# A change to a kernel

A Trainium2 kernel in raw Bass. Each change is traced through the code before it is run; then its result is given, and at the end why.

## The inputs

From the reference program:

~~~python
D_MODEL = 1024
BATCH = 1
SEQ = 256
DEPTH = 1
CONV_WIDTH = 512
CONV_K = 3
N_HEADS = 8
HEAD_DIM = 64
V_DIM = 2 * HEAD_DIM
ATTN_QK = N_HEADS * 2 * HEAD_DIM
ATTN_V = N_HEADS * V_DIM
Q_BLOCK = 128
N_BUCKETS = 32
MAX_DISTANCE = 128
N_EXPERTS = 32
TOP_K = 4
D_EXPERT = D_MODEL
SWIGLU_ALPHA = 1.702
SWIGLU_LIMIT = 7.0
MOE_BLOCK = 256
D_IN = 3 * CONV_WIDTH + 2 * ATTN_QK + ATTN_V + 2 * D_MODEL
EPS = 1e-6
kernel_name = "hybrid_conv_diffattn_moe_adaln_block"
_drawn_inputs = setup_inputs
def setup_inputs(seed: int = 0) -> dict:
    key = jax.random.key(seed)
    ks = jax.random.split(key, 32)
    f32 = jnp.float32
    L = DEPTH
    def nrm(k, shape, scale):
        return jax.random.normal(k, shape, f32) * scale
    return {
        'x': nrm(ks[0], (BATCH, SEQ, D_MODEL), 1.0),
        'c': nrm(ks[1], (BATCH, D_MODEL), 1.0),
        'w_ada': nrm(ks[2], (L, D_MODEL, 6 * D_MODEL), 0.5 * D_MODEL ** -0.5),
        'b_ada': nrm(ks[3], (L, 6 * D_MODEL), 0.02),
        'norm1_g': 1.0 + nrm(ks[4], (L, D_MODEL), 0.02),
        'norm2_g': 1.0 + nrm(ks[5], (L, D_MODEL), 0.02),
        'w_in': nrm(ks[6], (L, D_MODEL, D_IN), D_MODEL ** -0.5),
        'conv_w': nrm(ks[7], (L, CONV_K, CONV_WIDTH), CONV_K ** -0.5),
        'conv_b': nrm(ks[8], (L, CONV_WIDTH), 0.02),
        'w_out_conv': nrm(ks[9], (L, CONV_WIDTH, D_MODEL), CONV_WIDTH ** -0.5),
        'lambda_q1': nrm(ks[10], (L, HEAD_DIM), 0.1),
        'lambda_k1': nrm(ks[11], (L, HEAD_DIM), 0.1),
        'lambda_q2': nrm(ks[12], (L, HEAD_DIM), 0.1),
        'lambda_k2': nrm(ks[13], (L, HEAD_DIM), 0.1),
        'subln_g': 1.0 + nrm(ks[14], (L, V_DIM), 0.02),
        'w_o_attn': nrm(ks[15], (L, ATTN_V, D_MODEL), ATTN_V ** -0.5),
        'w_merge': nrm(ks[16], (L, D_MODEL, D_MODEL), D_MODEL ** -0.5),
        'w_router': nrm(ks[17], (L, D_MODEL, N_EXPERTS), D_MODEL ** -0.5),
        'b_router': nrm(ks[18], (L, N_EXPERTS), 0.01),
        'w_gate_up': nrm(ks[19], (L, N_EXPERTS, D_MODEL, 2 * D_EXPERT), D_MODEL ** -0.5),
        'b_gate_up': nrm(ks[20], (L, N_EXPERTS, 2 * D_EXPERT), 0.02),
        'w_down': nrm(ks[21], (L, N_EXPERTS, D_EXPERT, D_MODEL), D_EXPERT ** -0.5),
        'b_down': nrm(ks[22], (L, N_EXPERTS, D_MODEL), 0.02),
        'rel_bias_table': nrm(ks[23], (N_BUCKETS, N_HEADS), 0.5),
        'normf_g': 1.0 + nrm(ks[24], (D_MODEL,), 0.02),
    }
def setup_inputs(seed=0):
    import zlib
    import numpy as np
    out = dict(_drawn_inputs(seed))
    spreads = {}
    factors = {'norm1_g': 4.313,
     'norm2_g': 27.712,
     'conv_b': 57.152,
     'lambda_q1': 200.0,
     'lambda_q2': 200.0,
     'subln_g': 179.748,
     'b_router': 56.64,
     'b_gate_up': 64.0,
     'b_down': 200.0,
     'normf_g': 24.77,
     'lambda_k2': 6.813,
     'rel_bias_table': 7.046}
    for name, (base, spread) in spreads.items():
        noise = np.random.default_rng([zlib.crc32(name.encode()), seed]).standard_normal(out[name].shape)
        drawn = base * np.exp(spread * noise) if base else spread * noise
        out[name] = __import__('jax').numpy.asarray(drawn.astype(out[name].dtype))
    for name, factor in factors.items():
        out[name] = (out[name] * factor).astype(out[name].dtype)
    return out
~~~

## The kernel

This version passes the check below. Parts that the changes do not touch are left out, as marked.

~~~python
import math
from contextlib import ExitStack
import numpy as np
import concourse.bass as bass
from concourse import mybir
F32 = mybir.dt.float32
F32R = mybir.dt.float32r
I32 = mybir.dt.int32
ALU = mybir.AluOpType
ACT = mybir.ActivationFunctionType
AX = mybir.AxisListType.X
P = 128
D = 1024
S = 256
KD = D // P
T = S // P
CONV = 512
KC = CONV // P
H = 8
HD = 64
VD = 2 * HD
NB = 32
MAX_DISTANCE = 128
E = 32
# ... lines 25 to 30 left out
LAM_INIT = 0.8 - 0.6 * math.exp(-0.3 * 0)
MASKED = -3.0e38
TAKEN = 3.0e38
SLOT = 2048
# ... lines 35 to 40 left out
V_G1, V_G2, V_CB, V_CW, V_SUB, V_C = 0, 8, 16, 20, 32, 33
NVEC = 41
M_SH1, M_SC1, M_SH2, M_SC2 = 0, 8, 24, 32
C_ID, C_TRI, C_ONE, C_IOTA, C_THR, C_PAIR, C_FLIP = 0, 128, 256, 384, 448, 452, 454
# ... lines 45 to 47 left out
PANEL_COL = {CB: 0, CC: 512, CU: 1024, Q0: 1536, Q1: 2048, K0: 2560, K1: 3072, V0: 3584, V1: 4096,
# ... lines 49 to 80 left out
class Steps:
# ... lines 82 to 85 left out
    def done(self, ins):
        self.n += 1
        return ins.then_inc(self.sem, 1)
    def wait(self):
        self.eng.wait_ge(self.sem, self.value())
def dap(ap, offset, dims):
    return bass.AP(tensor=ap.tensor, offset=ap.offset + offset, ap=dims)
def block_kernel(nc, x, c, w_ada, b_ada, norm1_g, norm2_g, w_in, conv_w, conv_b, w_out_conv,
# ... lines 94 to 96 left out
    with ExitStack() as ctx:
# ... lines 98 to 108 left out
        x_sb = sb("x_sb", T * D)[:, :].rearrange("p (t n) -> p t n", t=T)
# ... lines 110 to 133 left out
        w_hi = [at(f"w_hi{n}", o_w[2 * n], SLOT, F32R)[:, :].rearrange("p (k n) -> p k n", k=4) for n in range(2)]
        w_lo = [at(f"w_lo{n}", o_w[2 * n + 1], SLOT, F32R)[:, :].rearrange("p (k n) -> p k n", k=4) for n in range(2)]
        x_hi = at("x_hi", o_hh, 2048, F32R)[:, :].rearrange("p (k n) -> p k n", k=KD)
        x_lo = at("x_lo", o_hl, 2048, F32R)[:, :].rearrange("p (k n) -> p k n", k=KD)
# ... lines 138 to 148 left out
        xn = r_xn[:, :].rearrange("p (t n) -> p t n", t=T)
# ... lines 150 to 158 left out
        hankel = r_gb[:, :].rearrange("p (h n) -> p h n", h=H)
# ... lines 160 to 163 left out
        bada = r_bada[:, :].rearrange("p (b n) -> p b n", b=4)
# ... lines 165 to 169 left out
        hot = r_conv[0:NB, 128:512]
        g_sb = r_conv[0:H, 512:896]
        rows = r_conv[0:NVEC, 896:1024]
        cs32 = r_cu[:, 1288:1544].rearrange("p (k n) -> p k n", k=KD)
        lam_rows = r_conv[0:1, 1280:1536].rearrange("p (a n) -> p a n", a=4)
        table = r_conv[0:NB, 1536:1544]
        lam_s = r_conv[0:1, 1544:1552]
        csig = r_conv[:, 1552:1560]
# ... lines 178 to 192 left out
        ident = cst[:, C_ID:C_ID + 128]
        tri = cst[:, C_TRI:C_TRI + 128]
        ones = cst[:, C_ONE:C_ONE + 128]
# ... lines 196 to 203 left out
        vecT = piece(NVEC)
# ... lines 205 to 207 left out
        wr = piece(KD * E).rearrange("p (k n) -> p k n", k=KD)
        wra = piece(KD * E).rearrange("p (k n) -> p k n", k=KD)
        wsh = piece(E)
        brb = piece(E)
        stat = piece(8)
# ... lines 213 to 216 left out
        nlam = piece(1)
# ... lines 218 to 236 left out
        ps = ctx.enter_context(nc.psum_tensor("ps", [P, 8, 512], F32))
        scratch = nc.dram_tensor("bias_rows", (H, 384), F32, kind="Internal").ap()
        first_landed = [sem(f"first{n}_landed") for n in range(KD)]
        stage_landed = [sem(f"stage{n}_landed") for n in range(WIDE)]
        slot_landed = [sem(f"slot{n}_landed") for n in range(NSLOT + TWICE)]
        ada_used, up_used, down_used = sem("ada_used"), sem("up_used"), sem("down_used")
        x_landed, rows_landed, ada_b_landed = sem("x_landed"), sem("rows_landed"), sem("ada_b_landed")
        ada_rest_landed = sem("ada_rest_landed")
        bada_cleared = sem("bada_cleared")
        bias_in, bias_out, bias_back = sem("bias_in"), sem("bias_out"), sem("bias_back")
        wr_landed, late_landed, nf_landed = sem("wr_landed"), sem("late_landed"), sem("nf_landed")
        vec_turned, vec_ready = sem("vec_turned"), sem("vec_ready")
        c_ready, lam_landed, lam_exp, lam_ready, lam_out = (sem("c_ready"), sem("lam_landed"), sem("lam_exp"),
                                                          sem("lam_ready"), sem("lam_out"))
        csig_ready = sem("csig_ready")
        g_made, g_ready, flip_done, flip_read, bias_whole = (sem("g_made"), sem("g_ready"), sem("flip_done"),
                                                             sem("flip_read"), sem("bias_whole"))
        sumsq, xn_ready, x_turned = sem("sumsq"), sem("xn_ready"), sem("x_turned")
        xT_act, xT_dve = sem("xT_act"), sem("xT_dve")
        mod_ready, mod_turned, modT_ready = sem("mod_ready"), sem("mod_turned"), sem("modT_ready")
        gate_rows, gates_ready, a1_ready = sem("gate_rows"), sem("gates_ready"), sem("a1_ready")
        half_done, hi_ready, lo_ready = sem("half_done"), sem("hi_ready"), sem("lo_ready")
        h_hi_ready, h_lo_ready, conv_hi, conv_lo = sem("h_hi_ready"), sem("h_lo_ready"), sem("conv_hi"), sem("conv_lo")
# ... lines 260 to 287 left out
        r_x_ready, r_o_ready, r_x1_ready, r_fin_ready = (
            sem("r_x_ready"), sem("r_o_ready"), sem("r_x1_ready"), sem("r_fin_ready"))
# ... lines 290 to 299 left out
        def wait_front_used(eng, what):
            if what[0] == "ada":
                eng.wait_ge(ada_used, KD * what[1] + what[2] + 1)
            else:
                eng.wait_ge(lo_ready, what[1] + 1)
        def wait_product(eng, p, h):
            eng.wait_ge(half_done, 2 * LAST_CHUNK[p] + h + 1)
# ... lines 307 to 313 left out
        def front_source(what):
# ... lines 315 to 318 left out
            if p in PANEL_COL:
                w, col = win, PANEL_COL[p]
            else:
                w = {OC0: w_out_conv, OC1: w_out_conv, WO0: w_o_attn, WO1: w_o_attn, MG0: w_merge, MG1: w_merge}[p]
                w, col = w[0].rearrange("(k p) n -> p k n", p=P), 512 * (p in (OC1, WO1, MG1))
# ... lines 324 to 326 left out
        def _(sp):
# ... lines 328 to 335 left out
            for t in range(T):
                sp.dma_start(x_sb[:, t, :], x_dram[t]).then_inc(x_landed, 16)
            sp.dma_start(cst[:, :], consts[:, 0:C_FLIP]).then_inc(rows_landed, 16)
            def ada_half(half):
                for c in range(4):
                    n = 4 * half + c
                    if n >= 5:
                        sp.wait_ge(ada_used, n - 4)
# ... lines 344 to 348 left out
                    if n == 0:
                        for i, v in enumerate((lambda_q1, lambda_k1, lambda_q2, lambda_k2)):
                            sp.dma_start(lam_rows[:, i, :], v).then_inc(lam_landed, 16)
                        sp.dma_start(table, rel_bias_table).then_inc(bias_in, 16)
                        sp.dma_start(hot, buckets).then_inc(bias_in, 16)
                        sp.dma_start(flip, consts[:, C_FLIP:C_FLIP + 128]).then_inc(bias_in, 16)
                    if n == 1:
                        sp.wait_ge(bada_cleared, 1)
                        for g in range(2):
                            sp.dma_start(bada[32 * g:32 * g + 32, 0:2, :],
                                         dap(b_ada, 1024 * g, [[0, 32], [512, 2], [1, 512]])).then_inc(ada_b_landed, 16)
            ada_half(0)
            for n, what in enumerate(STREAM):
# ... lines 362 to 369 left out
                if early == 0:
                    sp.wait_ge(x_turned, 1)
                elif early == 1:
                    sp.wait_ge(h_hi_ready, 2)
                    sp.wait_ge(h_lo_ready, 2)
                elif early == 2:
                    sp.wait_ge(scores_read, H)
# ... lines 377 to 384 left out
            for j in range(len(EARLY), NSLOT + TWICE):
# ... lines 386 to 389 left out
                elif j < 9 + STAGE:
                    sp.wait_ge(lo_ready, STAGE_LAST[j - 9] + 1)
                elif j < 11 + STAGE:
                    sp.wait_ge(half_done, 2 * (len(CHUNKS) - 1))
# ... lines 394 to 424 left out
        def _(pool):
            own = Steps(pool, pool_step)
            def root(dst, src, n, t=0):
                w = slice(t, t + src.shape[1])
                own.done(nc.gpsimd.tensor_scalar(padded[:, w], src, 1.0 / n, EPS, ALU.mult, ALU.add))
                own.wait()
                return nc.gpsimd.tensor_tensor(dst, padded[:, w], minus_half[:, w], ALU.pow)
            def root_of_halves(t):
                own.done(nc.gpsimd.tensor_tensor(stat[:, 4 + t:5 + t], stat[:, 4 + t:5 + t], stat[:, 6 + t:7 + t],
                                                 ALU.add))
                own.wait()
                return root(stat[:, 2 + t:3 + t], stat[:, 4 + t:5 + t], D, t)
            nc.gpsimd.memset(r_bada[:, 0:1024], 0.0).then_inc(bada_cleared, 1)
            own.done(nc.gpsimd.memset(minus_half, -0.5))
            pool.wait_ge(sumsq, 2)
            root(stat[:, 2:4], stat[:, 0:2], D).then_inc(r_x_ready, 1)
            pool.wait_ge(flip_read, 4)
            nc.gpsimd.affine_select(out=bias_t, in_=bias_t, compare_op=ALU.is_ge, fill=MASKED, base=P,
                                    pattern=[[0, H], [-1, S]], channel_multiplier=1).then_inc(bias_whole, 1)
            for h in range(H):
# ... lines 445 to 448 left out
            pool.wait_ge(scores_done, H)
            pool.wait_ge(o_turned, H)
            nc.gpsimd.memset(bgu, 0.0).then_inc(kv_dead, 1)
            pool.wait_ge(pT_ready, H)
            pool.wait_ge(o_ready, H)
# ... lines 454 to 459 left out
            for t in range(T):
                nc.gpsimd.tensor_copy(acc[:, t, :], x_sb[:, t, :]).then_inc(acc_started, 1)
            for t in range(T):
                pool.wait_ge(fin_sumsq, 2 * t + 2)
                root_of_halves(t).then_inc(r_fin_ready, 1)
        @block.tensor
# ... lines 466 to 482 stand in the diff
                wait_chunk(pe, ("ada", b, k))
                buf = front_chunk(STREAM.index(("ada", b, k)))[0]
                for g in range(4):
                    m = pe.matmul(ps[32 * g:32 * g + 32, 6, :], cs32[:, k, :], buf[:, 512 * g:512 * g + 512],
                                  start=(k == 0), stop=(k == KD - 1))
                m.then_inc(ada_used, 1)
# ... lines 489 to 495 stand in the diff
                for r in range(4):
                    m = pe.matmul(ps[32 * r:32 * r + 32, 6, :], cs32[:, 2 * c + r // 2, :],
                                  ada_first[4 * half + c][:, 512 * r:512 * r + 512], start=(c == 0), stop=(c == 3))
                m.then_inc(ada_used, 1)
            def mod_turn(b):
                for j in range(4):
                    row = mod[b][:, j * P:j * P + P]
                    if b < 2:
                        m = pe.matmul(ps[:, 7, 2 * j:2 * j + 2], row, pair_sum, start=True, stop=True)
# ... lines 505 to 515 stand in the diff
                    hi, lo = x_hi, x_lo
                    pe.wait_ge(h_lo_ready, 1 if n < 3 else 2)
                elif p in (OC0, OC1):
                    hi, lo = b_hi, b_lo
                    pe.wait_ge(conv_lo, 1)
                elif p in (WO0, WO1):
                    hi, lo = o_hi, o_lo
                    pe.wait_ge(oT_ready, H)
                else:
                    hi, lo = x_hi, x_lo
                    pe.wait_ge(m_lo, 2 * j + 2)
                pe.wait_ge(lo_ready, n + 1)
                wh, wl = w_hi[n % 2], w_lo[n % 2]
                ends = n == LAST_CHUNK[p]
                for h in range(2):
                    bank = panel_bank(p, h)
                    if n in (1, 2):
                        pe.wait_ge(xT_act, 2)
                        pe.wait_ge(xT_dve, 2)
                    elif j == 0 and p > Q0:
                        wait_evacuated(pe, Q0 if p == Q1 else p - 1, h)
                    if n == 2 and h == 1:
                        pe.wait_ge(mod_ready, 2)
                        pe.wait_ge(modT_ready, 1)
                        mod_turn(1)
                    if p in (V0, V1, MG0, MG1):
                        toks = slice(h * P, h * P + P)
                        parts = [(ps[:, bank, :], x_part[:, 4 * j + k, toks], w_part[:, k, :])
                                 for k in range(4) for x_part, w_part in ((hi, wh), (hi, wl), (lo, wh))]
                        groups = [parts]
                    else:
                        groups = []
                        for blk in range(2):
                            col = (2 * h + blk) * P
                            groups.append([(ps[:, bank, blk * S:blk * S + S], w_part[:, k, col:col + P],
                                            x_part[:, 4 * j + k, :])
                                           for k in range(4) for w_part, x_part in ((wh, hi), (wh, lo), (wl, hi))])
                    for group in groups:
                        for i, (out_ap, lhs, rhs) in enumerate(group):
                            first = group is groups[0] and j == 0 and i == 0
                            last = group is groups[-1] and ends and i == len(group) - 1
                            m = pe.matmul(out_ap, lhs, rhs, start=first, stop=last, skip_group_check=True)
                    m.then_inc(half_done, 1)
            def attention(n):
                if n < H:
# ... lines 561 to 568 left out
                    for m in range(2):
                        q, k = qT[HD * m:HD * m + HD, n, :], kT[HD * m:HD * m + HD, n, :]
                        pe.matmul(ps[:, 2 + m, 0:P], q[:, 0:P], k[:, 0:P], start=True, stop=True)
                        mm = pe.matmul(ps[:, 2 + m, P:P + S], q[:, P:S], k, start=True, stop=True)
                    mm.then_inc(scores_done, 1)
                if 1 <= n <= H:
# ... lines 575 to 577 left out
                    for j in range(3):
                        mm = pe.transpose(ps[:, 4, j * P:j * P + P], attn[:, j * P:j * P + P], ident)
                    mm.then_inc(attn_turned, 1)
                if 2 <= n <= H + 1:
# ... lines 582 to 592 left out
                if 3 <= n <= H + 2:
# ... lines 594 to 597 left out
                    for t in range(T):
                        mm = pe.transpose(ps[:, 7, t * P:t * P + P], o_n[:, t, :], ident)
                    mm.then_inc(o_turned, 1)
            def mod_step(n):
                if n < 2:
                    pe.wait_ge(mod_ready, n + 3)
                    pe.wait_ge(oT_ready, H)
                    pe.wait_ge(modT_ready, n + 2)
# ... lines 606 to 609 left out
                if n == 2:
                    pe.wait_ge(modT_ready, 4)
                else:
                    pe.wait_ge(gates_ready, 1)
                for half in range(2):
                    r = 32 * (g + half)
                    mm = pe.matmul(ps[:, 6 + half, :], ones[r:r + 1, :], mod[b][r:r + 1, :], start=True, stop=True)
                mm.then_inc(gate_rows, 1)
            def turn_x1(half, t):
                pe.wait_ge(x1_ready, 2 * half + t + 1)
                for k in range(4):
                    mm = pe.transpose(ps[:, 2 + 2 * t + half, k * P:k * P + P],
                                      x_sb[:, t, 512 * half + k * P:512 * half + k * P + P], ident)
                mm.then_inc(x1_turned, 1)
            def route(half, t):
# ... lines 625 to 628 left out
                for k in range(4 * half, 4 * half + 4):
                    mm = pe.matmul(ps[:, 6 + t, 0:E], x1T[:, k, t * P:t * P + P], wra[:, k, :],
                                   start=(k == 0), stop=(k == KD - 1))
                if half:
                    mm.then_inc(logits_done, 1)
            for n in range(len(CHUNKS)):
# ... lines 635 to 644 stand in the diff
                    pe.wait_ge(bias_back, 16)
                    for b in range(4):
                        pe.matmul(ps[:, 2 + b, :], flip, hankel[:, 2 * b:2 * b + 2, :], start=True,
                                  stop=True).then_inc(flip_done, 1)
                for kind, step in AFTER.get(n, []):
                    if kind == "att":
                        attention(step)
                    else:
                        mod_step(step)
                if n == ROUTER_BIAS:
                    pe.wait_ge(wra_ready, 1)
                    pe.wait_ge(gates_ready, 2)
                    pe.matmul(ps[:, 7, 0:E], ones, wsh, start=True, stop=True).then_inc(bias_r_done, 1)
# ... lines 658 to 667 left out
            def gate_up_bias(i):
                pe.wait_ge(gu_free, i + 1)
                pe.wait_ge(sel_ready, i + 1)
                for j in range(2):
                    for g in range(2):
                        col = 1024 * g + 512 * j
                        pe.matmul(ps[CAP * g:CAP * g + CAP, j, :], sel, bgu[:, col:col + 512],
# ... lines 675 to 679 left out
            pe.matmul(ps[:, 2, E:2 * E], ones, mask[:, 0, :], start=True, stop=False)
            pe.matmul(ps[:, 2, E:2 * E], tri, mask[:, 1, :], start=False, stop=True).then_inc(pos_done, 1)
            pe.matmul(ps[:, 3, 0:E], ones, mask[:, 0, :], start=True, stop=False)
            pe.matmul(ps[:, 3, 0:E], ones, mask[:, 1, :], start=False, stop=True).then_inc(pos_done, 1)
# ... lines 684 to 712 left out
            def pair(m, last):
                for p in range(2):
# ... lines 715 to 722 left out
                    for k in range(KD):
# ... lines 724 to 727 left out
                        for j in range(2):
                            for g in range(2):
                                col = 1024 * g + 512 * j
# ... lines 731 to 770 left out
            for n, (half, t, bank) in enumerate(LAST_PARTS):
# ... lines 772 to 775 left out
        def _(act):
            own = Steps(act, act_step)
            act.dma_start(rows[V_C:V_C + KD, :], c[0].rearrange("(k n) -> k n", n=P)).then_inc(rows_landed, 16)
            act.dma_start(rows[V_G1:V_G1 + KD, :], norm1_g[0].rearrange("(k n) -> k n", n=P)).then_inc(rows_landed, 16)
            act.dma_start(rows[V_G2:V_G2 + KD, :], norm2_g[0].rearrange("(k n) -> k n", n=P)).then_inc(rows_landed, 16)
# ... lines 781 to 783 left out
            act.dma_start(rows[V_SUB:V_SUB + 1, :], subln_g).then_inc(rows_landed, 16)
            for t in range(T):
                act.wait_ge(x_landed, 16 * T)
                act.activation(xn[:, t, :], x_sb[:, t, :], ACT.Square, accum_out=stat[:, t:t + 1]).then_inc(sumsq, 1)
            act.wait_ge(vec_ready, 1)
# ... lines 789 to 796 stand in the diff
                               ACT.Copy).then_inc(xT_act, 1)
            def h_parts(half):
                act.wait_ge(a1_ready, half + 1)
                act.wait_ge(xT_act, 2)
                act.wait_ge(xT_dve, 2)
                for k in range(4 * half, 4 * half + 4):
                    ins = act.activation(x_hi[:, k, :], hT[:, k, :], ACT.Identity, scale=a1[:, k:k + 1],
                                         bias=modT[:, M_SH1 + k:M_SH1 + k + 1])
                ins.then_inc(h_hi_ready, 1)
            def split(n):
                wait_chunk(act, ("w", n))
                if n >= 2:
                    act.wait_ge(half_done, 2 * (n - 2) + 2)
                src = front_chunk(STREAM.index(("w", n)))[0][:, :].rearrange("p (k n) -> p k n", k=4)
                act.activation(w_hi[n % 2], src, ACT.Copy).then_inc(hi_ready, 1)
# ... lines 812 to 835 left out
            def attention(n):
                if n < H:
                    act.wait_ge(scores_read, n + 1)
                    for s in range(4):
                        b, m = s // 2, s % 2
                        seg = logit[:, m, 0:P] if b == 0 else logit[:, m, P:P + S]
# ... lines 842 to 844 left out
                if 1 <= n <= H:
# ... lines 846 to 849 left out
                if 2 <= n <= H + 1:
                    act.wait_ge(pv_done, n - 1)
                    for t in range(T):
                        ins = own.done(act.activation(junk[:, 0:P], ps[:, 5, t * P:t * P + P], ACT.Square,
                                                      accum_out=oss[:, t:t + 1]))
                        own.wait()
                    act.activation(junk[:, P:P + 1], junk[:, 0:1], ACT.Copy).then_inc(osq_done, 1)
# ... lines 857 to 873 stand in the diff
                        evacuate(p, h)
# ... lines 875 to 881 stand in the diff
                        act.activation(bias_t[:, 2 * b:2 * b + 2, :],
                                       ps[:, 2 + b, :].rearrange("p (h n) -> p h n", h=2),
                                       ACT.Copy).then_inc(flip_read, 1)
                for kind, step in AFTER.get(n, []):
                    if kind == "att":
                        attention(step)
# ... lines 888 to 896 left out
                if p in (WO0, WO1) and n == LAST_CHUNK[p]:
                    for q in (2 * (p == WO1), 2 * (p == WO1) + 1):
                        act.wait_ge(m_ready, q + 1)
                        act.activation(x_hi[:, 2 * q:2 * q + 2, :], mT[:, 2 * q:2 * q + 2, :],
                                       ACT.Copy).then_inc(m_hi, 1)
            act.activation(scrap[:, 0:1], ones[:, 0:1], ACT.Exp)
            for half in range(2):
                for t in range(T):
# ... lines 905 to 907 left out
                    act.activation(junk2, x_sb[:, t, 512 * half:512 * half + 512], ACT.Square,
                                   accum_out=stat[:, 4 + 2 * half + t:5 + 2 * half + t]).then_inc(x1_sumsq, 1)
# ... lines 910 to 921 left out
            act.dma_start(nfb, dap(normf_g, 0, [[0, P], [1, D]])).then_inc(nf_landed, 16)
# ... lines 923 to 936 left out
            for n, (half, t, bank) in enumerate(LAST_PARTS):
# ... lines 938 to 940 left out
                act.activation(junk2, acc[:, t, 512 * half:512 * half + 512], ACT.Square,
                               accum_out=stat[:, 4 + 2 * half + t:5 + 2 * half + t]).then_inc(fin_sumsq, 1)
        @block.vector
        def _(v):
            own = Steps(v, dve_step)
            def normalise(dst, src, r):
# ... lines 947 to 977 stand in the diff
                if b >= 2:
                    v.wait_ge(ada_rest_landed, 64)
                v.tensor_tensor(mod[b], ps[:, 6, :], bada[:, b, :], ALU.add).then_inc(mod_ready, 1)
            def mod_cols(b):
                v.wait_ge(mod_turned, b + 1)
                if b < 2:
                    dst = modT[:, 0:16].rearrange("p (g h j) -> p g h j", g=2, h=2)[:, :, b, :]
                    src = ps[:, 7, 0:8].rearrange("p (j g) -> p g j", g=2)
                else:
                    dst = modT[:, 16 * (b - 1):16 * b].rearrange("p (g j) -> p g j", g=4)
                    src = ps[:, 7, :].rearrange("p (j g r) -> p g j r", j=4, r=32)[:, :, :, 0]
                v.tensor_copy(dst, src).then_inc(modT_ready, 1)
            def scale1(half):
                v.wait_ge(modT_ready, half + 1)
                ks = slice(4 * half, 4 * half + 4)
                v.scalar_tensor_tensor(out=a1[:, ks], in0=modT[:, M_SC1 + 4 * half:M_SC1 + 4 * half + 4], scalar=1.0,
                                       in1=vecT[:, V_G1 + 4 * half:V_G1 + 4 * half + 4],
                                       op0=ALU.add, op1=ALU.mult).then_inc(a1_ready, 1)
                v.wait_ge(a1_ready, half + 1)
            def h_parts(half):
                v.wait_ge(xT_act, 2)
                v.wait_ge(xT_dve, 2)
                for k in range(4 * half, 4 * half + 4):
                    own.done(v.tensor_scalar(h_sb[:, k, :], hT[:, k, :], a1[:, k:k + 1],
                                             modT[:, M_SH1 + k:M_SH1 + k + 1], ALU.mult, ALU.add))
                own.wait()
                v.wait_ge(h_hi_ready, half + 1)
                ks = slice(4 * half, 4 * half + 4)
                v.tensor_tensor(x_lo[:, ks, :], h_sb[:, ks, :], x_hi[:, ks, :], ALU.subtract).then_inc(h_lo_ready, 1)
            def split(n):
                v.wait_ge(hi_ready, n + 1)
                src = front_chunk(STREAM.index(("w", n)))[0][:, :].rearrange("p (k n) -> p k n", k=4)
                v.tensor_tensor(w_lo[n % 2], src, w_hi[n % 2], ALU.subtract).then_inc(lo_ready, 1)
            def attention(n, between):
                if n < H:
# ... lines 1013 to 1021 left out
                    own.wait()
# ... lines 1023 to 1026 left out
                if 3 <= n <= H + 2:
                    h = n - 3
                    v.wait_ge(oT_hi, h + 1)
                    v.scalar_tensor_tensor(out=o_lo[:, h, :], in0=ps[:, 7, 0:S], scalar=sub[:, 0:1],
                                           in1=o_hi[:, h, :], op0=ALU.mult, op1=ALU.subtract).then_inc(oT_ready, 1)
                if n < H:
                    v.wait_ge(exp_done, n + 1)
                    own.done(v.reciprocal(inv, sums))
                    own.wait()
                    own.done(v.tensor_scalar(inv[:, 1:4:2], inv[:, 1:4:2], nlam, None, ALU.mult))
                    own.wait()
# ... lines 1038 to 1041 left out
                    own.wait()
                    if n >= 1:
                        v.wait_ge(attn_turned, n)
                    for b in range(2):
                        ins = v.scalar_tensor_tensor(out=attn[:, segs[b]], in0=logit[:, 0, segs[b]],
# ... lines 1047 to 1063 left out
            def router_weights():
                v.wait_ge(modT_ready, 4)
                own.done(v.scalar_tensor_tensor(out=a2, in0=modT[:, M_SC2:M_SC2 + KD], scalar=1.0,
                                                in1=vecT[:, V_G2:V_G2 + KD], op0=ALU.add, op1=ALU.mult))
                own.wait()
                v.wait_ge(wr_landed, 32)
                own.done(v.tensor_tensor(wra, wr, modT[:, M_SH2:M_SH2 + KD].unsqueeze(2).broadcast_to([P, KD, E]),
                                         ALU.mult))
                own.wait()
                own.done(v.tensor_reduce(wsh, wra.rearrange("p k n -> p n k"), AX, ALU.add))
                own.wait()
                v.tensor_tensor(wra, wr, a2.unsqueeze(2).broadcast_to([P, KD, E]), ALU.mult).then_inc(wra_ready, 1)
            def conv_u(h):
# ... lines 1077 to 1081 left out
                v.tensor_tensor(cu[:, 2 * h:2 * h + 2, 2:2 + S], ps[:, h, :].rearrange("p (b n) -> p b n", b=2),
                                cT[:, 2 * h:2 * h + 2, :], ALU.mult).then_inc(bank_free[h], 1)
            def conv_tap(j):
                wait_evacuated(v, CU, 0)
                wait_evacuated(v, CU, 1)
                own.wait()
                for k in range(KC):
                    w = vecT[:, V_CW + j * KC + k:V_CW + j * KC + k + 1]
                    tap = cu[:, k, j:j + S]
                    if j == 0:
                        own.done(v.tensor_scalar(cT[:, k, :], tap, w, vecT[:, V_CB + k:V_CB + k + 1],
                                                 ALU.mult, ALU.add))
                    else:
                        own.done(v.scalar_tensor_tensor(out=cT[:, k, :], in0=tap, scalar=w, in1=cT[:, k, :],
                                                        op0=ALU.mult, op1=ALU.add))
            def merge_a(p, h):
                q = 2 * (p == OC1) + h
                wait_product(v, p, h)
                v.tensor_tensor(mT[:, 2 * q:2 * q + 2, :], ps[:, h, :].rearrange("p (b n) -> p b n", b=2),
                                ga[:, 2 * q:2 * q + 2, :], ALU.mult).then_inc(bank_free[h], 1)
            def merge_b(p, h):
# ... lines 1103 to 1105 left out
                v.tensor_tensor(g, ps[:, h, :].rearrange("p (b n) -> p b n", b=2), g, ALU.mult).then_inc(bank_free[h], 1)
                wait_evacuated(v, p, h)
                v.tensor_tensor(mT[:, 2 * q:2 * q + 2, :], mT[:, 2 * q:2 * q + 2, :], g, ALU.add).then_inc(m_ready, 1)
            def merged_lo(q):
                v.wait_ge(m_hi, q + 1)
                v.tensor_tensor(x_lo[:, 2 * q:2 * q + 2, :], mT[:, 2 * q:2 * q + 2, :], x_hi[:, 2 * q:2 * q + 2, :],
                                ALU.subtract).then_inc(m_lo, 1)
            def residual(half, t):
                n, cols = 2 * half + t, slice(512 * half, 512 * half + 512)
                p = (MG0, MG1)[half]
                tmp = r_cu[:, 512:1024] if n % 2 else r_cu[:, 1032:1544]
                wait_product(v, p, t)
                v.tensor_tensor(tmp, ps[:, t, :], g1b[:, cols], ALU.mult).then_inc(bank_free[t], 1)
                wait_evacuated(v, p, t)
                v.tensor_tensor(x_sb[:, t, cols], x_sb[:, t, cols], tmp, ALU.add).then_inc(x1_ready, 1)
# ... lines 1121 to 1132 stand in the diff
                what = STREAM.index(("w", n))
                if STREAM[what + 1:what + 2] and STREAM[what + 1][0] == "ada" and STREAM[what + 1][2] == KD - 1:
                    mod_rows(STREAM[what + 1][1] + 1)
                ends = n == LAST_CHUNK[p]
                for h in range(2 if ends else 0):
                    if p == CU:
                        conv_u(h)
                    elif p in (OC0, OC1):
                        merge_a(p, h)
                    elif p in (WO0, WO1):
                        merge_b(p, h)
                    elif p == MG0:
                        residual(0, h)
# ... lines 1146 to 1155 stand in the diff
                if ends and p in (WO0, WO1):
                    for q in (2 * (p == WO1), 2 * (p == WO1) + 1):
                        merged_lo(q)
                for kind, step in steps:
                    if kind == "att":
                        attention(step, split_next)
                    else:
                        mod_step(step)
                if n in CONV_TAPS:
                    conv_tap(CONV_TAPS.index(n))
                if n == CONV_TAPS[-1]:
                    own.wait()
                    v.tensor_tensor(bT, bT, cT, ALU.mult).then_inc(conv_ready, 1)
                if n == ROUTER_WEIGHTS:
                    router_weights()
                if n == BDOWN_SCALED:
                    v.wait_ge(late_landed, 32)
                    v.wait_ge(gates_ready, 2)
                    v.tensor_tensor(y2[0:E, :], y2[0:E, :], g2b[0:E, :], ALU.mult).then_inc(y_ready, 1)
                if n == ROUTER_BIAS + 1:
                    v.wait_ge(bias_r_done, 1)
                    v.tensor_tensor(brb, brb, ps[:, 7, 0:E], ALU.add).then_inc(bias_r_ready, 1)
# ... lines 1178 to 1180 left out
            v.tensor_copy(x1T[:, 4:8, P:S], ps[:, 5, :].rearrange("p (k n) -> p k n", k=4)).then_inc(x1T_dve, 1)
            def select(e):
                src = ident[:, bass.ds(e, 1)] if not isinstance(e, int) else ident[:, e:e + 1]
                v.tensor_copy(sel, src.broadcast_to([P, CAP])).then_inc(sel_ready, 1)
            select(0)
            v.tensor_copy(scrap[:, 1:2], ones[:, 0:1]).then_inc(gu_free, 1)
            for t in range(T):
                own.done(v.memset(lg[t][:, E:E + TOPK], TAKEN))
                own.done(v.memset(rep[:, t, TOPK:8], TAKEN))
            for t in range(T):
                v.wait_ge(logits_done, t + 1)
                v.wait_ge(r_x1_ready, t + 1)
                own.done(v.scalar_tensor_tensor(out=lg[t][:, 0:E], in0=ps[:, 6 + t, 0:E], scalar=stat[:, 2 + t:3 + t],
                                                in1=brb, op0=ALU.mult, op1=ALU.add))
            own.wait()
            for t in range(T):
                own.done(v.max(top[:, t, :], lg[t][:, 0:E]))
            own.wait()
            own.done(v.tensor_copy(rep[:, :, 0:TOPK], top[:, :, 0:TOPK]))
            v.tensor_scalar(ntop, top[:, :, 0], -1.0, None, ALU.mult).then_inc(lg_ready, 1)
            own.wait()
            for t in range(T):
                own.done(v.match_replace(left[:, t, :], rep[:, t, :], lg[t], -TAKEN))
            own.wait()
# ... lines 1205 to 1209 left out
            own.wait()
            own.done(v.tensor_reduce(wsum, ex, AX, ALU.add))
            own.wait()
            own.done(v.reciprocal(wsum, wsum))
            own.wait()
            for t in range(T):
                v.tensor_scalar(comb[:, t, :], ex[:, t, :], wsum[:, t:t + 1], None, ALU.mult).then_inc(comb_ready, 1)
# ... lines 1217 to 1219 left out
            own.wait()
# ... lines 1221 to 1225 left out
            def tokens_in():
# ... lines 1227 to 1230 left out
                for qs in (slice(0, 2), slice(2, 4)):
                    own.done(v.tensor_tensor(dst[:, qs], src[:, qs], per_chunk(a2, qs), ALU.mult))
                    own.wait()
                    v.tensor_tensor(dst[:, qs], dst[:, qs], per_chunk(modT[:, M_SH2:M_SH2 + KD], qs),
                                    ALU.add).then_inc(xg_ready, 1)
# ... lines 1236 to 1238 left out
            own.wait()
            own.done(v.tensor_scalar(over[:, 0:ROUNDS - 1], thr, cntm, None, ALU.is_lt))
            own.wait()
            own.done(v.tensor_reduce(last_f, over[:, 0:ROUNDS - 1], AX, ALU.add))
            own.wait()
            own.done(v.tensor_scalar(last_f, last_f, float(E // 2), float(E // 2 - 1), ALU.mult, ALU.add))
            own.wait()
# ... lines 1246 to 1250 left out
            v.tensor_copy(st[0:E, :], ps[0:E, 7, 0:S]).then_inc(st_ready, 1)
            v.wait_ge(st_ready, 1)
            v.tensor_copy(scrap[:, 2:3], ones[:, 0:1]).then_inc(acc_ready, 1)
            v.wait_ge(acc_started, T)
            own.wait()
            def accumulate(m):
                for t in range(T):
                    v.wait_ge(scatter_done, 2 * m + t + 1)
                    ins = v.tensor_tensor(acc[:, t, :], acc[:, t, :],
# ... lines 1260 to 1263 left out
            def pair(m, last):
                for p in range(2):
# ... lines 1266 to 1277 left out
                    if p == 1:
                        v.wait_ge(wp_turned, m + 1)
                        v.tensor_copy(st, ps[:, 7, 0:S]).then_inc(st_ready, 1)
# ... lines 1281 to 1292 left out
                    own.wait()
                    v.wait_ge(sig_ready, i + 1)
                    v.tensor_tensor(act_sb, lin, sig, ALU.mult).then_inc(act_ready, 1)
# ... lines 1296 to 1301 left out
                    for half in range(2):
                        rows_in = slice(CAP * half, CAP * half + CAP)
                        ins = v.tensor_tensor(y2[CAP * p:CAP * p + CAP, 512 * half:512 * half + 512],
# ... lines 1305 to 1315 left out
            for n, (half, t, bank) in enumerate(LAST_PARTS):
                part = acc[:, t, 512 * half:512 * half + 512]
                v.wait_ge(last_scatter, n + 1)
                v.tensor_tensor(part, part, ps[:, bank, :], ALU.add).then_inc(fin_ready, 1)
            v.wait_ge(nf_landed, 16)
            for n in range(2 * T):
# ... lines 1322 to 1324 left out
                v.scalar_tensor_tensor(out=acc[:, t, cols], in0=acc[:, t, cols], scalar=stat[:, 2 + t:3 + t],
                                       in1=nfb[:, cols], op0=ALU.mult, op1=ALU.mult).then_inc(y_out, 1)
# ... lines 1327 to 1332 left out
def constants():
# ... lines 1334 to 1343 left out
    hot = (distance_bucket(dist)[None, :] == np.arange(NB)[:, None]).astype(np.float32)
# ... lines 1345 to 1348 left out
def kernel(**inputs):
# ... lines 1350 to 1352 left out
    cst, hot = constants()
# ... lines 1354 to 1362 left out
~~~

## The check

Each version is built for the chip and then run in the instruction-level simulator with its race detector on. The run must end, and the outputs must be finite and agree with the reference within bounds. A version can fail by a data race, a semaphore race, a deadlock, NaN or inf, wrong values, a read of memory that it has not written, or a refusal by the build. The simulator fills memory that was never written with NaN and refuses most reads of bytes that still belong to an earlier tile.

## Change 1, to the kernel above

~~~diff
--- before.py
+++ after.py
@@ -466,17 +466,20 @@
         def _(pe):
             pe.wait_ge(rows_landed, 16 * 7)
             pe.transpose(ps[:, 7, 0:NVEC], rows, ident[0:NVEC, 0:NVEC]).then_inc(vec_turned, 1)
-            pe.wait_ge(bias_in, 48)
-            pe.matmul(ps[0:H, 6, 0:384], table, hot, start=True, stop=True).then_inc(g_made, 1)
-            for t in range(T):
-                pe.wait_ge(xn_ready, t + 1)
-                for k in range(KD):
-                    m = pe.transpose(ps[:, 2 + k // 2, (k % 2) * S + t * P:(k % 2) * S + t * P + P],
-                                     xn[:, t, k * P:k * P + P], ident)
-            m.then_inc(x_turned, 1)
-            pe.wait_ge(lam_out, 1)
-            pe.wait_ge(vec_ready, 1)
-            pe.matmul(ps[:, 7, 0:1], ones[0:1, :], lam_s[:, 4:5], start=True, stop=True).then_inc(lam_ready, 1)
+            def turn_x():
+                for t in range(T):
+                    pe.wait_ge(xn_ready, t + 1)
+                    for k in range(KD):
+                        m = pe.transpose(ps[:, 2 + k // 2, (k % 2) * S + t * P:(k % 2) * S + t * P + P],
+                                         xn[:, t, k * P:k * P + P], ident)
+                m.then_inc(x_turned, 1)
+            def bias_rows():
+                pe.wait_ge(bias_in, 48)
+                pe.wait_ge(vec_ready, 1)
+                pe.matmul(ps[0:H, 7, 128:512], table, hot, start=True, stop=True).then_inc(g_made, 1)
+            def lam_column():
+                pe.wait_ge(lam_out, 1)
+                pe.matmul(ps[:, 7, 16:17], ones[0:1, :], lam_s[:, 4:5], start=True, stop=True).then_inc(lam_ready, 1)
             def ada_chunk(b, k):
                 if k == 0:
                     pe.wait_ge(mod_ready, b + 1)
@@ -489,7 +492,6 @@
             def ada_first_chunk(half, c):
                 if c == 0 and half == 0:
                     pe.wait_ge(c_ready, 1)
-                    pe.wait_ge(g_ready, 1)
                 elif c == 0:
                     pe.wait_ge(mod_ready, 1)
                 pe.wait_ge(first_landed[4 * half + c], 32)
@@ -505,11 +507,34 @@
                     else:
                         m = pe.transpose(ps[:, 7, j * P:j * P + P], row, ident)
                 m.then_inc(mod_turned, 1)
-            for c in range(4):
-                ada_first_chunk(0, c)
+            ada_first_chunk(0, 0)
+            turn_x()
+            ada_first_chunk(0, 1)
+            ada_first_chunk(0, 2)
+            ada_first_chunk(0, 3)
+            pe.wait_ge(vec_ready, 1)
             pe.wait_ge(mod_ready, 1)
-            pe.wait_ge(lam_ready, 2)
             mod_turn(0)
+            def product_by_pass(n):
+                pe.wait_ge(h_hi_ready, 1 if n < 3 else 2)
+                pe.wait_ge(hi_ready, n + 1)
+                wh, wl = w_hi[n % 2], w_lo[n % 2]
+                for step, (w_part, x_part) in enumerate(((wh, x_hi), (wh, x_lo), (wl, x_hi))):
+                    if step == 1:
+                        pe.wait_ge(h_lo_ready, 1 if n < 3 else 2)
+                    if step == 2:
+                        pe.wait_ge(lo_ready, n + 1)
+                    for h in range(2):
+                        for blk in range(2):
+                            col = (2 * h + blk) * P
+                            for k in range(4):
+                                m = pe.matmul(ps[:, h, blk * S:blk * S + S], w_part[:, k, col:col + P],
+                                              x_part[:, 4 * (n == 3) + k, :],
+                                              start=(n == 0 and step == 0 and blk == 0 and k == 0),
+                                              stop=(n == 3 and step == 2 and blk == 1 and k == 3),
+                                              skip_group_check=True)
+                        if step == 2:
+                            m.then_inc(half_done, 1)
             def product(n):
                 p, j = CHUNKS[n]
                 if p in PANEL_COL:
@@ -635,10 +660,16 @@
                 what = STREAM.index(("w", n)) + 1
                 if what < len(STREAM) and STREAM[what][0] == "ada":
                     ada_chunk(*STREAM[what][1:])
-                if n in (1, 2):
-                    ada_first_chunk(1, 2 * n - 2)
-                    ada_first_chunk(1, 2 * n - 1)
-                product(n)
+                if n == 1:
+                    bias_rows()
+                    lam_column()
+                if n == 2:
+                    for c in range(4):
+                        ada_first_chunk(1, c)
+                if n in (0, 3):
+                    product_by_pass(n)
+                else:
+                    product(n)
                 if n == FLIP_AFTER:
                     wait_evacuated(pe, V0, 0)
                     wait_evacuated(pe, V0, 1)
@@ -789,8 +820,6 @@
             act.activation(csig, vecT[:, V_C:V_C + KD], ACT.Sigmoid).then_inc(csig_ready, 1)
             act.wait_ge(lam_exp, 1)
             act.activation(lam_s[:, 2:4], lam_s[:, 0:2], ACT.Exp).then_inc(lam_exp, 1)
-            act.wait_ge(g_ready, 1)
-            act.dma_start(scratch, g_sb).then_inc(bias_out, 16)
             act.wait_ge(x_turned, 1)
             for b in (1, 3):
                 act.activation(hT[:, 2 * b:2 * b + 2, :], ps[:, 2 + b, :].rearrange("p (k n) -> p k n", k=2),
@@ -857,17 +886,9 @@
                 if 3 <= n <= H + 2:
                     act.wait_ge(o_turned, n - 2)
                     act.activation(o_hi[:, n - 3, :], ps[:, 7, 0:S], ACT.Copy, scale=sub[:, 0:1]).then_inc(oT_hi, 1)
+            h_parts(0)
             split(0)
-            h_parts(0)
-            act.wait_ge(bias_out, 16)
-            act.wait_ge(ada_used, 4)
-            act.dma_start(hankel, dap(scratch, 0, [[1, P], [384, H], [1, S]])).then_inc(bias_back, 16)
             split(1)
-            for g in range(4):
-                act.dma_start(bada[32 * g:32 * g + 32, 2:4, :],
-                              dap(b_ada, SLOT + 512 * g, [[0, 32], [SLOT, 2], [1, 512]])).then_inc(ada_rest_landed, 16)
-            act.dma_start(wr, w_router[0].rearrange("(k p) n -> p k n", p=P)).then_inc(wr_landed, 16)
-            act.dma_start(brb, dap(b_router, 0, [[0, P], [1, E]])).then_inc(wr_landed, 16)
             for n, (p, j) in enumerate(CHUNKS):
                 if n == LAST_CHUNK[p]:
                     for h in range(2):
@@ -875,7 +896,21 @@
                 if n + 2 < len(CHUNKS):
                     split(n + 2)
                 if n == 1:
+                    act.wait_ge(g_ready, 1)
+                    act.dma_start(scratch, g_sb).then_inc(bias_out, 16)
                     h_parts(1)
+                if n == 2:
+                    act.wait_ge(bias_out, 16)
+                    act.wait_ge(ada_used, 4)
+                    act.dma_start(hankel, dap(scratch, 0, [[1, P], [384, H], [1, S]])).then_inc(bias_back, 16)
+                if n == 3:
+                    for g in range(4):
+                        act.dma_start(bada[32 * g:32 * g + 32, 2:4, :],
+                                      dap(b_ada, SLOT + 512 * g,
+                                          [[0, 32], [SLOT, 2], [1, 512]])).then_inc(ada_rest_landed, 16)
+                if n == 5:
+                    act.dma_start(wr, w_router[0].rearrange("(k p) n -> p k n", p=P)).then_inc(wr_landed, 16)
+                    act.dma_start(brb, dap(b_router, 0, [[0, P], [1, E]])).then_inc(wr_landed, 16)
                 if n == FLIP_AFTER:
                     for b in range(4):
                         act.wait_ge(flip_done, b + 1)
@@ -947,31 +982,32 @@
                 return v.tensor_scalar(dst, src, r, None, ALU.mult)
             v.wait_ge(vec_turned, 1)
             v.tensor_copy(vecT, ps[:, 7, 0:NVEC]).then_inc(vec_ready, 1)
+            v.wait_ge(csig_ready, 1)
+            own.done(v.tensor_tensor(csig, csig, vecT[:, V_C:V_C + KD], ALU.mult))
+            own.wait()
+            v.tensor_copy(cs32, csig.unsqueeze(2).broadcast_to([P, KD, 32])).then_inc(c_ready, 1)
+            v.wait_ge(r_x_ready, 1)
+            for t in range(T):
+                normalise(xn[:, t, :], x_sb[:, t, :], stat[:, 2 + t:3 + t]).then_inc(xn_ready, 1)
             v.wait_ge(lam_landed, 64)
             lam = lam_rows.rearrange("p (a b) n -> p a b n", b=2)
             own.done(v.tensor_tensor(lam[:, :, 0, :], lam[:, :, 0, :], lam[:, :, 1, :], ALU.mult))
             own.wait()
             v.tensor_reduce(lam_s[:, 0:2], lam[:, :, 0, :], AX, ALU.add).then_inc(lam_exp, 1)
-            v.wait_ge(g_made, 1)
-            v.tensor_copy(g_sb, ps[0:H, 6, 0:384]).then_inc(g_ready, 1)
-            v.wait_ge(csig_ready, 1)
-            own.done(v.tensor_tensor(csig, csig, vecT[:, V_C:V_C + KD], ALU.mult))
-            own.wait()
-            v.tensor_copy(cs32, csig.unsqueeze(2).broadcast_to([P, KD, 32])).then_inc(c_ready, 1)
-            v.wait_ge(r_x_ready, 1)
-            for t in range(T):
-                normalise(xn[:, t, :], x_sb[:, t, :], stat[:, 2 + t:3 + t]).then_inc(xn_ready, 1)
-            v.wait_ge(lam_exp, 2)
-            own.done(v.tensor_tensor(lam_s[:, 4:5], lam_s[:, 3:4], lam_s[:, 2:3], ALU.subtract))
-            own.wait()
-            v.tensor_scalar(lam_s[:, 4:5], lam_s[:, 4:5], -LAM_INIT, None, ALU.add).then_inc(lam_out, 1)
-            v.wait_ge(lam_ready, 1)
-            v.tensor_copy(nlam, ps[:, 7, 0:1]).then_inc(lam_ready, 1)
             v.tensor_scalar(sub, vecT[:, V_SUB:V_SUB + 1], 1.0 - LAM_INIT, None, ALU.mult)
             v.wait_ge(x_turned, 1)
             for b in (0, 2):
                 v.tensor_copy(hT[:, 2 * b:2 * b + 2, :],
                               ps[:, 2 + b, :].rearrange("p (k n) -> p k n", k=2)).then_inc(xT_dve, 1)
+            v.wait_ge(lam_exp, 2)
+            own.done(v.tensor_tensor(lam_s[:, 4:5], lam_s[:, 3:4], lam_s[:, 2:3], ALU.subtract))
+            own.wait()
+            v.tensor_scalar(lam_s[:, 4:5], lam_s[:, 4:5], -LAM_INIT, None, ALU.add).then_inc(lam_out, 1)
+            def bias_and_lam():
+                v.wait_ge(g_made, 1)
+                v.tensor_copy(g_sb, ps[0:H, 7, 128:512]).then_inc(g_ready, 1)
+                v.wait_ge(lam_ready, 1)
+                v.tensor_copy(nlam, ps[:, 7, 16:17]).then_inc(lam_ready, 1)
             def mod_rows(b):
                 v.wait_ge(ada_used, 4 * (b + 1) if b < 2 else KD * b)
                 v.wait_ge(ada_b_landed, 32)
@@ -1121,12 +1157,16 @@
             mod_rows(0)
             mod_cols(0)
             scale1(0)
+            h_parts(0)
             split(0)
-            h_parts(0)
             split(1)
             for n, (p, j) in enumerate(CHUNKS):
                 if n == 1:
+                    bias_and_lam()
                     mod_rows(1)
+                    mod_cols(1)
+                    scale1(1)
+                    h_parts(1)
                 def split_next():
                     if n + 2 < len(CHUNKS):
                         split(n + 2)
@@ -1146,10 +1186,6 @@
                 steps = AFTER.get(n, [])
                 if not steps or steps[0][0] != "att":
                     split_next()
-                if n == 1:
-                    mod_cols(1)
-                    scale1(1)
-                    h_parts(1)
                 if n == CONV_LO:
                     v.wait_ge(conv_hi, 1)
                     v.tensor_tensor(b_lo, bT, b_hi, ALU.subtract).then_inc(conv_lo, 1)
~~~

### Trace

1. The hunks, in order.
- PE head: the `x` transposes become `turn_x()`. `bias_rows()` moves from `ps[0:H, 6, 0:384]` to `ps[0:H, 7, 128:512]` and waits `bias_in`, `vec_ready`. `lam_column()` moves from `ps[:, 7, 0:1]` to `ps[:, 7, 16:17]` and waits `lam_out`.
- `ada_first_chunk`: the wait `g_ready >= 1` is dropped (bank 6).
- PE order: `ada_first_chunk(0, 0)`, `turn_x()`, chunks 1 to 3, `mod_turn(0)` with `vec_ready` in place of `lam_ready >= 2`. New `product_by_pass` on banks 0 and 1.
- PE loop: `bias_rows`, `lam_column` at n = 1, four `ada_first_chunk(1, c)` at n = 2, `product_by_pass` at n = 0 and 3.
- ACT head: the `scratch` store is removed.
- ACT: `h_parts(0)` before `split(0)`; `hankel`, `bada`, `wr`, `brb` loads removed from the head.
- ACT loop: `scratch` store at n = 1, `hankel` at n = 2, `bada[.., 2:4]` at n = 3, `wr` and `brb` at n = 5.
- DVE head: reordered; new `bias_and_lam()` reads bank 7 twice.
- DVE loop: `h_parts(0)` before `split(0)`; at the top of n = 1 stand `bias_and_lam`, `mod_rows(1)`, `mod_cols(1)`, `scale1(1)`, `h_parts(1)`.
- DVE loop tail: the old n = 1 block after `split_next()` is removed.

2. Head, is there a cycle? PE `ada_first_chunk(0, 0)` needs `c_ready`, which DVE gives after `csig_ready` and before `normalise`. `turn_x` needs `xn_ready`, given next. ACT waits `lam_exp >= 1`, given by the DVE reduce, then raises it to 2, then waits `x_turned`. DVE copies `hT`, waits `lam_exp >= 2`, gives `lam_out`. `mod_rows(0)` needs `ada_used >= 4`, reached after `ada_first_chunk(0, 3)`. Every wait has a producer that does not depend on it.

3. Bank 6 without `g_ready`. The bias matmul has left bank 6, so nothing precedes the first ada chunk there. The transposes of `turn_x` sit inside that group but write banks 2 to 5, and the written-bits of bank 6 stay. `ada_first_chunk(1, 0)` keeps `pe.wait_ge(mod_ready, 1)`, which closes the overwrite.

4. `product_by_pass`, n = 0. `start` is true for step 0, blk 0, k 0, once for h = 0 and once for h = 1. It clears the bits of each bank; blk 1 finds clear bits and overwrites, and steps 1, 2 and trip n = 3 accumulate. That is the first idiom in the Trainium skill, "PSUM — Partial Sum Buffer". `half_done` rises twice per trip, only at step 2, so counts are 2 after n = 0 and 8 after n = 3. `x_part[:, 4 * (n == 3) + k, :]` matches j = 1 at n = 3. `panel_bank` and `CHUNKS` are left out, so banks 0 and 1 for this panel cannot be confirmed from the printed lines.

5. The new DVE order at n = 1, against `split`. DVE runs `split(0)`, `split(1)` (`lo_ready` = 2). At n = 0 it has no attention step, so `split_next()` gives `split(2)` and `lo_ready` = 3. This needs `hi_ready >= 3`, from ACT `split(2)` at its n = 0, which waits `half_done >= 2`, given by `product_by_pass(0)`. At n = 1 DVE waits `g_made`, `lam_ready`, then `ada_used >= 8` in `mod_rows(1)`. PE gives `ada_used` = 8 at its n = 2, after `product(1)`, which needs `lo_ready >= 2` and `h_lo_ready >= 1`, both given. `product(2)` needs `lo_ready >= 3`, given at DVE n = 0. At h = 1 it waits `mod_ready >= 2`, runs `mod_turn(1)`, and DVE `mod_cols(1)` follows. No cycle so far.

6. ACT at n = 1 and `split(3)`. ACT `split(3)` waits `half_done >= 4`, from `product(1)`, then `g_ready`, then `h_parts(1)` on `a1_ready >= 2`. DVE `h_parts(1)` waits `h_hi_ready >= 2` from it. If chunk 1 ends its panel, ACT evacuates after `half_done >= 4`, also met. DVE `split(3)` now comes after `h_parts(1)`, and PE step 2 of n = 3 waits `lo_ready >= 4`, reached there. Whether SP holds the chunk loads on `lo_ready` in a way that blocks `first_landed[4..7]` is in lines left out. The printed waits form no deadlock.

7. Bank 7 before n = 1. `mod_turn(0)` writes `ps[:, 7, 0:8]` after `vec_ready >= 1`, which covers the `vecT` read. DVE `mod_cols(0)` reads it, and later gives `h_lo_ready` in `h_parts(0)`. PE waits `h_lo_ready >= 1` at step 1 of `product_by_pass(0)`, before `bias_rows`. `scale1(0)` waits `modT_ready >= 1`, so the read has completed earlier in that chain, and the write of `bias_rows` is ordered behind it.

8. Bank 7 at n = 1: can PE write while DVE reads? PE issues `pe.matmul(ps[0:H, 7, 128:512], ...)` with `g_made`, then waits only `lam_out >= 1`, long since given, then `pe.matmul(ps[:, 7, 16:17], ...)` with `lam_ready`. DVE runs `v.wait_ge(g_made, 1)` and at once `v.tensor_copy(g_sb, ps[0:H, 7, 128:512])`; `v.wait_ge(lam_ready, 1)` comes only after that copy. The copy reads partitions 0 to 7 of bank 7, quadrant 0. The second matmul writes all 128 partitions of bank 7, quadrant 0 included. PE has no wait on `g_ready` before it, and DVE has no wait on `lam_ready` before the copy. Earlier DVE waits do not help: `split(2)` depends on `half_done >= 2`, which precedes both matmuls. The Trainium skill, "PSUM — Partial Sum Buffer", states that a TensorE write and a VectorE read on one bank and quadrant collide even on disjoint columns. In the passing code the two results lay in banks 6 and 7. This pair is an unordered bank conflict.

9. Values in that bank. The `start=True` of `lam_column` clears bits, not data, so columns 128 to 511 keep the bias rows. Were the accesses ordered, the copy would be right.

10. `mod_turn(1)` writes `ps[:, 7, 0:8]` after `mod_ready >= 2`. That increment rides on the add of `mod_rows(1)`, issued after both copies of `bias_and_lam` on DVE's strict FIFO queue, with no same-engine wait between them. This is ordered only through that queue, and it lies after step 8 in any case.

11. `nlam` lost the PE wait `lam_ready >= 2`. DVE writes it and DVE reads it in `attention`, after many `own.wait()` on later instructions; no printed line waits on `lam_ready >= 2`. Semaphore `lam_ready` itself stays single-valued: DVE's increment follows its wait for PE's.

12. Moved loads. `hankel` waits `bias_out >= 16`, and PE reads it behind `bias_back >= 16`. `bada[.., 2:4]` is read behind `ada_rest_landed >= 64` and `wr` behind `wr_landed >= 32`, both kept. `table`, `hot`, `g_sb`, `lam_s` in `r_conv` now live until n = 1 or 2; `cs32` in `r_cu` is read at PE n = 2, before chunk 2 ends. What else shares `r_conv`, `r_gb`, `r_bada` is in lines left out.

13. Weighing. No printed wait forms a cycle. The first fault in program order is step 8: the `lam_column` matmul and the `g_sb` copy touch bank 7, quadrant 0, and no semaphore orders them in either direction on any schedule, though they overlap in time only on some. The aliasing questions of step 12 would also be races and come no earlier. A pass needs the detector to compare bytes alone on disjoint columns. The forecast is a data race in the form of a PSUM bank conflict.

Verdict before the run: it fails with a data race (chance of passing: 27 in 100).

### Result

The version failed with a data race.

~~~text
PsumBankConflict: PSUM bank conflict (core 0): DVE READ(ps) and the earlier PE WRITE(ps) both use PSUM bank 7, partitions 0-31, and nothing orders them: the earlier instruction is PE instruction #87 and engine DVE is only synchronized with PE instructions through #86.
Prior Instruction I-985 :  PE Matmult wait:S[lam_out]>=1 out=[dt.float32@ps_set+3600:[[4096, 128], [1, 1]]] in=[dt.float32@r_conv_62_set+1548:[[2048, 1], [1, 1]], dt.float32@cst_59_set+256:[[454, 1], [1, 128]]] start_tensor_calc=True stop_tensor_calc=True tile_size=(32, 128) tile_position=(0, 0)  update:S[lam_ready]++1
Current Instruction I-3922 : DVE TensorCopy wait:S[g_made]>=1 out=[dt.float32@r_conv_62_set+512:[[2048, 8], [1, 384]]] in=[dt.float32@ps_set+3712:[[4096, 8], [1, 384]]]  update:S[g_ready]++1
~~~

## Trying a fix

Step 8 of the trace found this fault. PE instruction #87 is its `lam_column` matmul, I-985; the DVE read is the `g_sb` copy, I-3922, which waits only for `g_made`, hence PE #86. A repair needs `g_ready` before that matmul. The reader of `nlam` and `mod_turn(1)` lack the dropped `lam_ready` handshake.

~~~diff
--- before.py
+++ after.py
@@ -480,4 +480,5 @@
             def lam_column():
                 pe.wait_ge(lam_out, 1)
+                pe.wait_ge(g_ready, 1)
                 pe.matmul(ps[:, 7, 16:17], ones[0:1, :], lam_s[:, 4:5], start=True, stop=True).then_inc(lam_ready, 1)
             def ada_chunk(b, k):
@@ -563,4 +564,5 @@
                         pe.wait_ge(mod_ready, 2)
                         pe.wait_ge(modT_ready, 1)
+                        pe.wait_ge(lam_ready, 2)
                         mod_turn(1)
                     if p in (V0, V1, MG0, MG1):
~~~

DVE raises `g_ready` from its bank 7 copy, so the second matmul now follows that read. The copy needs only `g_made`, already given, so no cycle arises. DVE reaches `lam_ready` = 2 before `mod_rows(1)`, and through `mod_turned` its later `nlam` reads follow that write. No count changes. The remaining risk is a second fault among left-out loads and shared regions, which the early stop may have hidden. Chance of passing: 79 in 100.

The patched version passed the check.

The run confirms that the patched version passes in the simulator; it was not run on a chip. `pe.wait_ge(g_ready, 1)` cures the fault. It gives up the freedom of `lam_column` to overlap the `g_sb` copy, and PE reaches `product(1)` behind that copy. No run is shown with that wait alone, without `pe.wait_ge(lam_ready, 2)`, so the need for the second wait is unproven. The sentence above that a repair needs `g_ready` before that matmul is too strict: making the `g_sb` copy wait for `lam_ready >= 1` would also order the pair, though no run of it is shown.

## Why change 1 failed

The rule comes from the Trainium skill, "PSUM — Partial Sum Buffer": two engines on one bank and quadrant must be ordered, whatever the columns. Before the change the bias rows lay in bank 6 and the lambda column in bank 7, so the two could not meet.

A chip is harmed whenever the two overlap in time: the page gives `PSUM_COLLISION`, status 1004 and mostly wrong read data.

The trace in hindsight. Step 8 decided it and holds.

Step 13's doubt is settled by the message: between two engines in PSUM the detector compares bank and quadrant, not bytes. Step 10's ordering of `mod_turn(1)` through DVE's queue was not reported; the patched version adds `pe.wait_ge(lam_ready, 2)` there, and no run past the first fault without it is shown. That wait also orders the `nlam` write of step 11 ahead of its later readers, through `mod_turned`. Step 7's chain through `h_lo_ready` is unchanged in the patched version, which passed with it.

Step 4 ("j = 1 at n = 3", banks 0 and 1) rested on `CHUNKS` and `panel_bank`. Step 5 ("no attention step", `ada_used` = 8) rested on `AFTER` and `STREAM`. Steps 6 and 12 left SP's waits and buffer sharing open. The patched version keeps those lines and passed, which settles these doubts for the simulator alone.

To carry over. When a change moves two matmul results into one PSUM bank, check that each VectorE or ScalarE access to that bank and quadrant is ordered, by a semaphore or a chain of them, against every matmul that writes there, not just against its own producer. Disjoint columns give no protection.
